# A change to a kernel

A Trainium2 kernel in raw Bass. Each change is traced through the code before it is run; then its result is given, and at the end why.

## The inputs

From the reference program:

~~~python
D_MODEL = 1024
BATCH = 1
SEQ = 256
DEPTH = 2
D_MLSTM = D_MODEL
N_MLSTM_HEADS = 4
MLSTM_HEAD_DIM = D_MLSTM // N_MLSTM_HEADS
D_CONV = D_MODEL
N_CONV_GROUPS = 8
D_MIX = D_MLSTM + D_CONV
D_IN_PROJ = 2 * D_MLSTM + 2 * D_CONV
MLSTM_CONV_K = 4
CONFORMER_CONV_K = 31
CHUNK = 128
D_FF = 4 * D_MODEL
N_ADA = 6
EPS = 1e-6
DEPTH_2 = 1
MEM_LEN = 256
RMS_EPS = 1e-6
NEG_INF = -1e30
FORCE = 1e6
POOL_WINDOWS = (2, 4, 8, 16)
POOL_GROUPS = len(POOL_WINDOWS)
POOL_GROUP_DIM = D_MODEL // 8
POOL_WIDTH = POOL_GROUPS * POOL_GROUP_DIM
NSA_HEADS = 16
NSA_KV_HEADS = 4
NSA_GROUP = NSA_HEADS // NSA_KV_HEADS
HEAD_DIM = 64
NSA_WIDTH = NSA_HEADS * HEAD_DIM
KV_WIDTH = NSA_KV_HEADS * HEAD_DIM
CMP_LEN = 32
CMP_STRIDE = 16
SEL_BLOCK = 64
N_SELECT = 16
WINDOW = 512
NSA_Q_BLOCK = 64
X_HEADS = 4
X_HEAD_DIM = 128
X_WIDTH = X_HEADS * X_HEAD_DIM
N_BUCKETS = 32
MAX_DISTANCE = 128
PEER_HEADS = 8
N_KEYS = 128
N_EXPERTS = N_KEYS * N_KEYS
PEER_QDIM = 256
PEER_HALF = PEER_QDIM // 2
def setup_inputs(seed=0):
    out = dict(first_inputs(seed))
    for name, value in second_inputs(seed + 1).items():
        if name != "x":
            out[name + "_2"] = value
    return out
def setup_inputs(seed=0):
    import zlib
    import numpy as np
    out = dict(_drawn_inputs(seed))
    spreads = {}
    factors = {'b_conv_m': 5.224,
     'g_mh': 3.716,
     'b_dw': 3.966,
     'g_cn': 2.967,
     'b_cn': 8.0,
     'pe_k_2': 64.0,
     'g_mem_2': 8.0,
     'g_ffn_2': 5.874,
     'rel_bias_2': 3.061,
     'pool_scale_2': 3.895}
    for name, (base, spread) in spreads.items():
        noise = np.random.default_rng([zlib.crc32(name.encode()), seed]).standard_normal(out[name].shape)
        drawn = base * np.exp(spread * noise) if base else spread * noise
        out[name] = __import__('jax').numpy.asarray(drawn.astype(out[name].dtype))
    for name, factor in factors.items():
        out[name] = (out[name] * factor).astype(out[name].dtype)
    return out
~~~

## The kernel

This version passes the check below. Parts that the changes do not touch are left out, as marked.

~~~python
from contextlib import ExitStack
import concourse.bass as bass
import numpy as np
from concourse import mybir
ALU = mybir.AluOpType
ACT = mybir.ActivationFunctionType
AX = mybir.AxisListType
F32 = mybir.dt.float32
U32 = mybir.dt.uint32
P = 128
T = 256
D = 1024
CT = D // P
# ... lines 14 to 16 left out
FF = 4 * D
# ... lines 18 to 21 left out
SLOT = 2048
# ... lines 23 to 30 left out
B_CONV_M, G_MH, B_DW, G_CN, B_CN = 80, 88, 96, 104, 112
# ... lines 32 to 36 left out
NCMP = (T - CMP_LEN) // CMP_STRIDE + 1
# ... lines 38 to 40 left out
PH, TOPK = 8, 16
# ... lines 42 to 45 left out
SLOTS = 2 * PH * TOPK
SINGLES = SLOTS - 8
GROUPS = [(m, BATCH) for m in range(0, SINGLES, BATCH)] + [(m, 1) for m in range(SINGLES, SLOTS)]
WEIGHED = {n: [] for n in range(SLOTS)}
# ... lines 50 to 55 left out
QUERY_AT = {h: 2 * TOPK * (h - AHEAD) + (8 if h > AHEAD else 20) if h >= AHEAD else 6 for h in range(1, PH)}
# ... lines 57 to 61 left out
RETRIEVED = {u: [TOPK * (u - AHEAD) + k for k in (3, 7, 11)] for u in range(4, 2 * PH)} | {1: [OPENING] * 3, 2: [22, 23, 24], 3: [27, 30, 33]}
# ... lines 63 to 89 left out
def job_columns(a, name, l, j):
# ... lines 91 to 96 left out
    if name in ("q0", "q1", "q2", "q3"):
        starts = [512 + 256 * int(name[1]) + HD * (r + 2 * hf) for r in range(2) for hf in range(2)]
# ... lines 99 to 118 left out
def lay_out(a):
# ... lines 120 to 123 left out
    ada = np.concatenate([a["w_ada"][l].T for l in range(DEPTH)]).reshape(DEPTH * ADA_TILES, P, D)
    out["ada_first"] = ada[:ADA_FIRST].reshape(2, PAIRS, P, D).transpose(1, 2, 0, 3)
    out["ada_rest"] = ada[ADA_FIRST:].reshape(-1, 2, P, D).transpose(0, 2, 1, 3)
# ... lines 127 to 138 left out
        for lo in (0, HD):
# ... lines 140 to 167 left out
def build_program(nc, a, out):
    ctx = ExitStack()
    with ctx:
# ... lines 171 to 188 left out
        ada_in = cut(2048 * ADA_BUFS).rearrange("p (b m d) -> p b m d", b=ADA_BUFS, d=D)
# ... lines 190 to 218 left out
        h_tok = piece(8192, 2048).rearrange("p (s d) -> p s d", s=2)
# ... lines 220 to 223 left out
        uv = [piece(lo, 2 * D) for lo in (18432, 22528, 6144, 14336, 16384, 4096, 12288, 20480, 24576, 10240, 26624)]
# ... lines 225 to 230 left out
        row_square = tmp[:, 2:4, :].rearrange("p c t -> p (c t)")
        aside = sb("aside", [P, SLOT + D])
        memT = aside[:, 0:SLOT].rearrange("p (c t) -> p c t", t=T)
        kxT = aside[:, SLOT:SLOT + D].rearrange("p (c t) -> p c t", t=T)
        g_fin = aside[:, SLOT:SLOT + D]
# ... lines 236 to 240 left out
        def small_piece(lo, n, rows=P):
# ... lines 242 to 268 left out
        ada_first = region[:, 0:16384].rearrange("p (j m d) -> p j m d", j=PAIRS, d=D)
# ... lines 270 to 292 left out
        mstat = sb("mstat", [P, 2, 2])
        warm = sb("warm", [P, 1])
        top_v = small_piece(0, 64).rearrange("p (c k) -> p c k", k=TOPK)
        top_i = small_piece(64, 64).bitcast(U32).rearrange("p (c k) -> p c k", k=TOPK)
        top_f = small_piece(128, 64).rearrange("p (c k) -> p c k", k=TOPK)
        best = small_piece(192, 32).rearrange("p (c k) -> p c k", k=TOPK)
        pos = small_piece(224, 32).bitcast(U32).rearrange("p (c k) -> p c k", k=TOPK)
# ... lines 300 to 304 left out
        gate = small_piece(704, 256).rearrange("p (u k) -> p u k", k=TOPK)
        gsum = sb("gsum", [P, 2 * PH])
        v_mean = gsum[:, 8:16]
        dots = small_piece(960, 256).rearrange("p (u k) -> p u k", k=TOPK)
        wgt = small_piece(1216, 256).rearrange("p (u k) -> p u k", k=TOPK)
        query_late = [aside[:, 0:SLOT], first[:, 0:SLOT], small_piece(1536, SLOT)]
        iota16 = sb("iota16", [P, TOPK])
        bias_dram = nc.dram_tensor("bias_dram", (P, NH, 512), F32, kind="Internal").ap()
        pj = [ctx.enter_context(nc.psum_tensor(f"pj{i}", [P, 2, T], F32)) for i in range(2)]
        st = ctx.enter_context(nc.psum_tensor("st", [P, CT, T], F32))
        ms = [ctx.enter_context(nc.psum_tensor(f"ms{i}", [P, 2, T], F32)) for i in range(2)]
        sems = {}
        def sem(name):
            if name not in sems:
                sems[name] = ctx.enter_context(nc.semaphore(name))
            return sems[name]
# ... lines 321 to 341 left out
                else:
                    banks += 2 if name == "mix" else 1
                if k == 0:
                    banks += 1 if g == "x" else 2 * (s + 1)
            banks += 1
        X_BANK = banks
        block = ctx.enter_context(nc.Block())
        @block.sync
        def _(sp):
            sp.dma_start(c_act, a["c"].partition_broadcast(P)).then_inc(sem("c_in"), 16)
            n = 0
            for what in EARLY:
                if what == "x":
                    sp.dma_start(xT[:, :, :], a["x_cols"]).then_inc(sem("x_in"), 16)
                elif what == "cols":
                    sp.dma_start(pc[:, :, :], a["cols"]).then_inc(sem("params_in"), 16)
                elif what == "ring":
                    sp.dma_start(ring[:, n, :], a["ring_w"][n]).then_inc(ring_full[n], 16)
                    n += 1
                else:
                    j = int(what[3:])
                    sp.dma_start(ada_first[:, j], a["ada_first"][j]).then_inc(sem(f"ada_first{j}"), 16)
            sp.wait_ge(sem("ada_used"), ADA_FIRST - 2)
            sp.dma_start(memtok, a["mem_2"][0].rearrange("(s p) d -> p s d", p=P)).then_inc(sem("mem_in"), 16)
            sp.dma_start(pc2[:, :], a["cols2"]).then_inc(sem("params2_in"), 16)
            sp.dma_start(pe_T[:, :, :], a["pe_cols"]).then_inc(sem("params2_in"), 16)
            def load_layer(l):
                if l:
                    sp.wait_ge(sem("head_done"), H * l)
                sp.dma_start(wqkv[:, :, :, :], a["wqkv"][l]).then_inc(sem("wqkv_in"), 16)
                sp.dma_start(wg[:, :, :], a["wg"][l]).then_inc(sem("wg_in"), 16)
                sp.wait_ge(sem("x_spread"), 2 * l + 1)
                sp.dma_start(wvT, a["wvT"][l].rearrange("p (c d) -> p c d", d=DH)).then_inc(sem("wg_in"), 16)
                sp.dma_start(bg[0:2 * H, :], a["b_gates"][l].rearrange("(g o) -> g o", o=1)).then_inc(sem("wg_in"), 16)
            for n, (name, l, j) in enumerate(jobs):
                if n >= RING:
                    sp.wait_ge(sem("slot_used"), n - RING + 1)
                    sp.dma_start(ring[:, n % RING, :], a["ring_w"][n]).then_inc(ring_full[n % RING], 16)
                if name == "w_in" and j == 3:
                    load_layer(l)
                elif name == "gm0":
                    sp.dma_start(query_late[0], a["query_late"][0]).then_inc(sem("late_in"), 16)
                elif name == "gm2":
                    sp.wait_ge(sem("x_ready"), 2 * DEPTH * CT)
                    sp.dma_start(query_late[1], a["query_late"][1]).then_inc(sem("late_in"), 16)
                elif name == "nsa_out3":
                    sp.wait_ge(sem("scores_kept"), 2 * G)
                    sp.wait_ge(sem("mix_kept"), 1)
                    sp.dma_start(query_late[2], a["query_late"][2]).then_inc(sem("late_in"), 16)
            sp.wait_ge(sem("scores_kept"), len(UNITS))
# ... lines 392 to 398 stand in the diff
        def _(pool):
            nc.gpsimd.memset(ident[:, :], 0.0).then_inc(sem("pool_c"), 1)
            nc.gpsimd.memset(causal[:, :, :], 0.0).then_inc(sem("pool_c"), 1)
            nc.gpsimd.memset(pick[:, :, :], 0.0).then_inc(sem("pool_c"), 1)
            nc.gpsimd.memset(to_row[:, :, :], 0.0)
            nc.gpsimd.memset(bg[:, :], 0.0)
            nc.gpsimd.memset(ones[:, :], 1.0)
            nc.gpsimd.memset(vwide[:, :], 0.0)
            nc.gpsimd.memset(eps_col[:, :], EPS)
            nc.gpsimd.memset(tiny_col[:, :], 1e-36)
            nc.gpsimd.memset(rows_at[:, :], 0.0)
            nc.gpsimd.memset(zrow[:, :], 0.0).then_inc(sem("pool_c"), 1)
            pool.wait_ge(sem("pool_c"), 4)
            nc.gpsimd.affine_select(out=ident[:, :], in_=ident[:, :], compare_op=ALU.not_equal, fill=1.0, base=0,
                                    pattern=[[-1, P]], channel_multiplier=1)
            nc.gpsimd.affine_select(out=causal[:, :, :], in_=causal[:, :, :], compare_op=ALU.is_ge, fill=NEG, base=0,
                                    pattern=[[-P, 2], [1, T]], channel_multiplier=-1)
            nc.gpsimd.affine_select(out=to_row[:, 0:CT - 1, :], in_=to_row[:, 0:CT - 1, :], compare_op=ALU.not_equal, fill=1.0, base=0,
                                    pattern=[[1, CT - 1], [-1, CT]], channel_multiplier=0)
            nc.gpsimd.affine_select(out=rows_at.rearrange("p (q c) -> p q c", q=2), in_=rows_at.rearrange("p (q c) -> p q c", q=2),
                                    compare_op=ALU.not_equal, fill=1.0, base=0, pattern=[[-1, 2], [-2, 32]], channel_multiplier=1)
            for n, at in enumerate((0, 40, 80, 120)):
                pool.wait_ge(sem("pool_c"), 4 + n)
                nc.gpsimd.affine_select(out=fold[:, :], in_=fold[:, :], compare_op=ALU.not_equal, fill=1.0, base=-at,
                                        pattern=[[-1, 2 * H]], channel_multiplier=1).then_inc(sem("pool_c"), 1)
            for n in range(4):
                i = nc.gpsimd.affine_select(out=pick[:, :, :], in_=pick[:, :, :], compare_op=ALU.not_equal, fill=1.0, base=-32 * n,
                                            pattern=[[-1, H], [0, P]], channel_multiplier=1)
                if n < 3:
                    i.then_inc(sem("pool_c"), 1)
                    pool.wait_ge(sem("pool_c"), 9 + n)
            i.then_inc(sem("consts"), 1)
            nc.gpsimd.memset(has[:, :], 1.0).then_inc(sem("pool_c"), 1)
            pool.wait_ge(sem("pool_c"), 12)
            nc.gpsimd.affine_select(out=has[:, :], in_=has[:, :], compare_op=ALU.is_ge, fill=0.0, base=-(CMP_LEN - 1),
                                    pattern=[[0, 1]], channel_multiplier=1)
            nc.gpsimd.iota(iota16[:, :], pattern=[[1, TOPK]], base=0, channel_multiplier=0,
                           allow_small_or_imprecise_dtypes=True).then_inc(sem("pool_c"), 1)
            pool.wait_ge(sem(f"ada_first{PAIRS - 1}"), 16)
            for n in range((DEPTH * ADA_TILES - ADA_FIRST) // 2):
                if n >= ADA_BUFS:
                    pool.wait_ge(sem("ada_used"), ADA_FIRST + 2 * (n - ADA_BUFS + 1))
                pool.dma_start(ada_in[:, n % ADA_BUFS], a["ada_rest"][n]).then_inc(sem(f"ada_full{n % ADA_BUFS}"), 16)
            pool.wait_ge(sem("head_done"), H * DEPTH)
            pool.dma_start(onehot[0:N_BUCKETS, :], a["onehot"]).then_inc(sem("bias_in"), 16)
            pool.dma_start(rel[0:N_BUCKETS, :], a["rel_bias_2"]).then_inc(sem("bias_in"), 16)
            pool.wait_ge(sem("mix_ready"), DEPTH * CT)
            pool.dma_start(wgn[:, :, :], a["wgn"]).then_inc(sem("wgn_in"), 16)
            pool.dma_start(wcmp[0], a["wcmp"][0]).then_inc(sem("wcmp_in"), 16)
# ... lines 448 to 471 left out
            for n in range(2 * PH * TOPK):
                if n == 0 or n == 8:
                    pool.wait_ge(sem("ids_ready"), n // 8 + 1)
                elif n % TOPK == 0:
                    pool.wait_ge(sem("ids_ready"), n // TOPK + 2)
# ... lines 477 to 486 left out
                if n >= NBUF:
                    pool.wait_ge(sem("v_used"), n - NBUF + 1)
                if n >= SLOTS - 2:
# ... lines 490 to 495 left out
            for hf in range(2):
                for n in range(SLOTS - 2, SLOTS):
                    pool.wait_ge(sem("v_used"), n - NBUF + (3 if hf else 1))
                    i = 2 * hf + n % 2
                    nc.gpsimd.indirect_dma_start(
                        out=uv[n % NBUF][:, D * hf:D * hf + D], out_offset=None, in_=halves,
                        in_offset=bass.IndirectOffsetOnAxis(ap=half_ids[:, i:i + 1], axis=0)).then_inc(sem(f"uv_row{n % NBUF + 2 * hf}"), 16)
        @block.tensor
        def _(pe):
# ... lines 505 to 855 left out
            for m in range(2):
# ... lines 857 to 861 left out
                if m == 0:
                    pe.wait_ge(sem("cmp_kept"), 1)
                    for n in range(2):
                        lo, hi = 32 * n, 32 * n + 2 * NCMP
                        t = nc.tensor.transpose(ms[1 - n][:, 0, lo:hi], cmp_rows[lo:hi, :], ident[lo:hi, lo:hi])
# ... lines 867 to 899 left out
            acc = st.rearrange("p c t -> p (c t)").rearrange("p (s d) -> p s d", s=2)
            def turn_residual(s, lo=0, hi=CT):
                pe.wait_ge(sem("scores_kept"), 8 + 2 * (1 - s))
                for c in range(lo, hi):
                    i = nc.tensor.matmul(acc[:, s, P * c:P * c + P], xT[:, c, P * s:P * s + P], ident[:, :], start=(c % 4 == 0), stop=False)
                if hi == CT:
# ... lines 906 to 922 left out
            def values(u):
# ... lines 924 to 935 left out
                halves = [b[HD * hf:HD * hf + HD, 0, :].rearrange("p (a t) -> p a t", a=2) for hf in range(2)]
                for m in range(2):
                    for j in range(s + 1):
                        for hf, o in enumerate(halves):
                            nc.tensor.matmul(o, v2[:, m, j, HD * g:HD * g + HD], probsT[:, m, j, hf:R:2, :], start=(m == 0 and j == 0), stop=False)
                for hf, o in enumerate(halves):
                    i = nc.tensor.matmul(o, vc[0:nb, gp, lo:lo + HD], pcmpT[0:nb, hf:R:2, :], start=False, stop=True)
# ... lines 943 to 981 left out
            def mix_out(s):
                for half in range(2):
                    pe.wait_ge(sem("merge_drained"), 9 + 2 * s + half)
                    for j in ((1, 2, 3, 0) if half else range(4)):
                        for k in range(4 * half, 4 * half + 4):
                            i = nc.tensor.matmul(acc[:, s, 256 * j:256 * j + 256], merged[:, k, P * s:P * s + P], w_o[j][:, k, :],
# ... lines 988 to 990 left out
            def open_sums(s):
                pe.wait_ge(sem("tok_ready"), 3 * s + 2)
                pe.wait_ge(sem("x_tok_kept"), s + 1)
                for hf in range(2):
                    i = nc.tensor.matmul(acc[:, s, 512 * hf:512 * hf + 512], ident[:, :], x_tok[:, s, 512 * hf:512 * hf + 512], start=True, stop=False)
                i.then_inc(sem("sums_open"), 1)
            def to_channels(s):
                for hf in range(2):
                    pe.wait_ge(sem("tok_ready"), 3 * s + hf + 1)
                    b = take_bank().rearrange("p a t -> p (a t)")
                    for c in range(4):
                        i = nc.tensor.transpose(b[:, P * c:P * c + P], h_tok[:, s, 512 * hf + P * c:512 * hf + P * c + P], ident[:, :])
                    i.then_inc(sem("tok_turned"), 1)
                    if s == 0 and hf == 0:
# ... lines 1005 to 1054 left out
            for m in range(2 * PH * TOPK):
                u, k = divmod(m, TOPK)
# ... lines 1057 to 1063 left out
                if m >= SLOTS - 2:
                    pe.wait_ge(sem(f"uv_row{m % NBUF + 2}"), 16 * (m // NBUF + 1))
                for hf in range(2):
                    i = nc.tensor.matmul(acc[:, u % 2, 512 * hf:512 * hf + 512], diag[:, m % NDIAG, :], uv[m % NBUF][:, D + 512 * hf:D + 512 * hf + 512],
                                         start=False, stop=(u >= 2 * PH - 2 and k == TOPK - 1))
                    if m == SLOTS - 1 and hf == 0:
                        i.then_inc(sem("v_used"), 1)
                i.then_inc(sem("v_used"), 1)
        @block.scalar
        def _(act):
            steps = 0
            def link(i):
                nonlocal steps
                steps += 1
                i.then_inc(sem("act_step"), 1)
                act.wait_ge(sem("act_step"), steps)
# ... lines 1080 to 1083 left out
            def std_x():
# ... lines 1085 to 1087 left out
                nc.scalar.activation(x_inv, x_pos, ACT.Sqrt, bias=eps_col[:, 0:1], scale=1.0 / D).then_inc(sem("x_std"), 1)
            def norm_pair(n):
                act.wait_ge(sem("sums_kept"), n + 1)
                nc.scalar.activation(y_inv, y_sum, ACT.Sqrt, bias=eps_col[:, 0:1], scale=1.0 / D).then_inc(sem("y_std"), 1)
                act.wait_ge(sem("y_inv_ready"), n + 1)
                for s in range(2):
                    i = nc.scalar.activation(y_diag[:, P * s:P * s + P], ident[:, :], ACT.Copy, scale=y_inv[:, s:s + 1])
# ... lines 1095 to 1099 left out
            for c in range(CT):
                nc.scalar.activation(tmp[:, c, :], xT[:, c, :], ACT.Square).then_inc(sem("x_squared"), 1)
# ... lines 1102 to 1126 left out
            def drain_y(l, which, c, job, other=None):
# ... lines 1128 to 1131 left out
                nc.scalar.activation(y[:, c, :], src, ACT.Copy, scale=mod_scale[:, l, which, c:c + 1]).then_inc(sem("y_kept"), 1)
                if c > 1:
                    act.wait_ge(sem("y_summed"), CT * n + c)
                nc.scalar.activation(y_sq if c else y_acc, src, ACT.Square).then_inc(sem("proj_drained"), 1)
                bank += 1
                act.wait_ge(sem("y_kept"), CT * n + c + 1)
                nc.scalar.activation(yg_sq if c else yg_acc, y[:, c, :], ACT.Square).then_inc(sem("y_squared"), 1)
            def drain_u(l, js, other=None):
                for j in js:
                    drain(U[:, 2 * j:2 * j + 2, :], ACT.Sigmoid if j >= 12 or 4 <= j < 8 else ACT.Copy, job=("w_in", l, j), other=other)
# ... lines 1142 to 1146 left out
            for l in range(DEPTH):
# ... lines 1148 to 1153 left out
                else:
                    drain_u(l, W_IN_ORDER[:4])
                    act.wait_ge(sem("mem_in"), 16)
                    for t in range(2):
                        link(nc.scalar.activation(mem_square, memtok[:, t, :], ACT.Square, accum_out=mstat[:, 0, t:t + 1]))
                    nc.scalar.activation(mstat[:, 1, :], mstat[:, 0, :], ACT.Sqrt, bias=eps_col[:, 0:1], scale=1.0 / D).then_inc(sem("mem_std"), 1)
                    drain_u(l, W_IN_ORDER[4:8])
                    act.wait_ge(sem("mem_scaled"), 1)
                    for t in range(2):
                        i = nc.scalar.activation(memtok[:, t, :], memtok[:, t, :], ACT.Copy, scale=mstat[:, 1, t:t + 1])
# ... lines 1164 to 1167 left out
                    for m in range(CT):
                        i = nc.scalar.activation(memT[:, m, :], st[:, m, :], ACT.Copy, scale=pc2[:, G_MEM2 + m:G_MEM2 + m + 1])
                    i.then_inc(sem("memT_ready"), 1)
                for hp in range(2):
                    for s in range(2):
                        qkv += 1
                        act.wait_ge(sem("qkv_made"), qkv)
                        for h in (2 * hp, 2 * hp + 1):
                            i = nc.scalar.activation(vtok[:, s, DH * h:DH * h + DH], pj[bank % 2][:, h % 2, :], ACT.Identity, accum_out=v_mean[:, H * s + h:H * s + h + 1])
# ... lines 1177 to 1180 left out
                link(nc.scalar.activation(v_mean, v_mean, ACT.Copy, scale=-1.0 / DH))
# ... lines 1182 to 1184 left out
                for h in range(H):
# ... lines 1186 to 1191 left out
                    if h:
                        drain(qT[:, 2 * h - 2:2 * h, :], ACT.Copy)
                drain(qT[:, 6:8, :], ACT.Copy)
                for h in range(H):
                    drain(kT[:, 2 * h:2 * h + 2, :], ACT.Copy)
# ... lines 1197 to 1200 left out
                link(nc.scalar.activation(fgr[:, 0, :], ms[0][0:H, 1, :], ACT.Copy))
                link(nc.scalar.activation(fgr[:, 1, :], fgr[:, 0, :], ACT.Abs))
                link(nc.scalar.activation(fgr[:, 1, :], fgr[:, 1, :], ACT.Exp, scale=-1.0))
# ... lines 1204 to 1212 left out
                nc.scalar.activation(en_rows, st[0:64, 5, :], ACT.Exp, scale=-1.0)
                for h in range(H):
# ... lines 1215 to 1219 left out
                    nc.scalar.activation(qT[:, 2 * h:2 * h + 2, :], st[:, 6:8, :], ACT.Square).then_inc(sem("hm_squared"), 1)
# ... lines 1221 to 1224 left out
                nc.scalar.activation(vrow, st[0:64, 2, :], ACT.Sqrt, bias=tiny_col[0:64, 0:1], scale=1.0 / DH).then_inc(sem("var_std"), 1)
                keep_mem("memv0" if l else "memk0", l, ms[1][:, 0, :]).then_inc(sem("mem_kept"), 1)
                for b in range(4):
                    act.wait_ge(sem("gn_centred"), 4 * l + b + 1)
                    nc.scalar.activation(tmp[:, 2 * b:2 * b + 2, :], U[:, 16 + 2 * b:18 + 2 * b, :], ACT.Square).then_inc(sem("gn_squared"), 1)
                act.wait_ge(sem("var_made"), 2 * l + 2)
                nc.scalar.activation(vwide[:, :], ms[0][:, 0, :], ACT.Sqrt, bias=eps_col[:, 0:1], scale=1.0 / P).then_inc(sem("var_std"), 1)
                for c in range(CT):
                    if c % 2 == 0:
                        act.wait_ge(sem("gn_scaled"), 4 * l + c // 2 + 1)
                    nc.scalar.activation(U[:, 16 + c, :], U[:, 16 + c, :], ACT.Silu, bias=pc[:, l, B_CN + c:B_CN + c + 1],
                                         scale=pc[:, l, G_CN + c:G_CN + c + 1]).then_inc(sem("mix_ready"), 1)
# ... lines 1237 to 1243 left out
                for j in range(16):
# ... lines 1245 to 1247 left out
                    nc.scalar.activation(link_dst, link_dst, ACT.Square).then_inc(sem("proj_drained"), 1)
# ... lines 1249 to 1256 left out
            def drain2(dst, name, func=ACT.Copy, shape=None):
# ... lines 1258 to 1267 left out
            def keep_keys(m, name):
                nonlocal bank
                act.wait_ge(sem("slot_used"), job_at[(name, 2, 0)] + 1)
                for hf in range(2):
                    lo = HD * hf
                    i = nc.scalar.copy(k2T[m][lo:lo + HD, hf:G:2, :], pj[bank_of()][lo:lo + HD, :, :])
# ... lines 1274 to 1280 left out
            act.sem_inc(sem("cmpT_kept"), 1)
# ... lines 1282 to 1294 left out
            for hf in range(2):
                lo = HD * hf
                nc.scalar.copy(cmpk[lo:lo + HD, hf:G:2, :], ms[1][lo:lo + HD, 0, 0:2 * NCMP].rearrange("p (g c) -> p g c", g=2))
# ... lines 1298 to 1306 left out
            def keep_fill(name):
# ... lines 1308 to 1311 left out
                elif name == "mix":
                    for m in range(2):
                        act.wait_ge(sem("mixed"), m + 1)
                        for k in range(2):
                            c = 2 * m + k
                            i = nc.scalar.activation(poolT[:, c, :], pj[bank_of()][:, k, :], ACT.Copy, scale=pc2[:, POOL_SC2 + c:POOL_SC2 + c + 1])
# ... lines 1318 to 1320 left out
                    act.sem_inc(sem("mix_kept"), 1)
# ... lines 1322 to 1325 left out
                else:
                    j = int(name[4:])
                    drain2(poolT[:, 2 * j:2 * j + 2, :], name)
                    if j == 1:
                        act.wait_ge(sem("proj_drained"), bank)
                        act.sem_inc(sem("pool_kept"), 1)
            def exponentials(u):
# ... lines 1333 to 1336 left out
                if g == "x":
                    for h in range(XH):
                        i = nc.scalar.activation(pb[:, 0, h, :], pb[:, 0, h, :], ACT.Exp, bias=sv[:, 0, 1, h:h + 1], accum_out=sv[:, 1, 1, h:h + 1])
                else:
                    nb = NCMP if s else NCMP // 2
                    for r in range(R):
                        nc.scalar.activation(pcmp[:, u % 2, r, 0:nb], pcmp[:, u % 2, r, 0:nb], ACT.Exp, bias=sv[:, 0, 0, r:r + 1], accum_out=sv[:, 1, 0, r:r + 1])
                        for m in range(2):
                            i = nc.scalar.activation(pb[:, m, r, 0:n], pb[:, m, r, 0:n], ACT.Exp, bias=sv[:, 0, 1 + m, r:r + 1], accum_out=sv[:, 1, 1 + m, r:r + 1])
                i.then_inc(sem("exp_done"), 1)
            exponentials(0)
            for u, (g, s) in enumerate(UNITS):
# ... lines 1349 to 1367 left out
                act.sem_inc(sem("turned_kept"), 1)
# ... lines 1369 to 1381 left out
                act.sem_inc(sem("o_kept"), 1)
            merged_banks += 2
            nc.scalar.activation(warm[:, :], eps_col[:, :], ACT.Sqrt)
            acc = st.rearrange("p c t -> p (c t)").rearrange("p (s d) -> p s d", s=2)
            def keep_query(j):
# ... lines 1387 to 1390 left out
                act.sem_inc(sem("proj_drained"), 1)
# ... lines 1392 to 1395 left out
            def gate_exp(u):
                act.wait_ge(sem("best_ready"), u + 1)
                if u < 2:
                    act.wait_ge(sem("tok_ready"), 3 * u + 3)
                nc.scalar.activation(gate[:, u, :], gate[:, u, :], ACT.Exp, scale=row_inv[:, u % 2:u % 2 + 1], accum_out=gsum[:, u:u + 1])
            def weigh(g):
                first, size = GROUPS[g]
                u, k = divmod(first, TOPK)
                act.wait_ge(sem("u_used"), first + size)
                nc.scalar.activation(wgt[:, u, k:k + size], dots[:, u, k:k + size], ACT.Gelu, scale=row_inv[:, u % 2:u % 2 + 1]).then_inc(sem("gelu_done"), 1)
            def diagonals(g):
                first, size = GROUPS[g]
                act.wait_ge(sem("wgt_ready"), g + 1)
                for m in range(first, first + size):
                    u, k = divmod(m, TOPK)
                    if m >= NDIAG:
                        act.wait_ge(sem("v_used"), m - NDIAG + 1)
                    nc.scalar.activation(diag[:, m % NDIAG, :], ident[:, :], ACT.Copy, scale=wgt[:, u, k:k + 1]).then_inc(sem("diag_ready"), 1)
            def root_of_rows(s):
                link(nc.scalar.activation(mstat[:, 1, s:s + 1], mstat[:, 1, s:s + 1], ACT.Identity, bias=eps_col[:, 0:1], scale=1.0 / D))
                nc.scalar.activation(mstat[:, 1, s:s + 1], mstat[:, 0, s:s + 1], ACT.Sqrt, bias=mstat[:, 1, s:s + 1], scale=1.0 / D).then_inc(sem("row_std"), 1)
            def keep_rows(s):
                act.wait_ge(sem("x_turned"), 2)
                nc.scalar.copy(x_tok[:, s, :], acc[:, s, :]).then_inc(sem("x_tok_kept"), 1)
            for s in range(2):
                act.wait_ge(sem("acc_made"), 1 + 4 * s)
                link(nc.scalar.activation(row_square, acc[:, s, 512:D], ACT.Square, accum_out=mstat[:, 1, s:s + 1]))
                act.sem_inc(sem("row_std"), 1)
                for hf in range(2):
                    act.wait_ge(sem("tok_turned"), 2 * s + hf + 1)
                    nc.scalar.copy(hT[:, 4 * hf:4 * hf + 4, P * s:P * s + P], pj[bank_of()][:, :, :].rearrange("p a t -> p (a t)").rearrange("p (c t) -> p c t", t=P)).then_inc(sem("hp_ready"), 1)
                    act.wait_ge(sem("hp_ready"), 2 * s + hf + 1)
                    act.sem_inc(sem("proj_drained"), 1)
                    bank += 1
                act.wait_ge(sem("tok_ready"), 3 * s + 2)
                link(nc.scalar.activation(row_square, acc[:, s, 0:512], ACT.Square, accum_out=mstat[:, 0, s:s + 1]))
                if s:
                    keep_rows(1)
                    diagonals(0)
                else:
                    root_of_rows(0)
                act.wait_ge(sem("query0_made"), s + 1)
                nc.scalar.copy(qpT[:, 0:2, P * s:P * s + P], pj[bank_of()][:, :, 0:P]).then_inc(sem("qp_kept"), 1)
                act.wait_ge(sem("qp_kept"), s + 1)
                act.sem_inc(sem("proj_drained"), 1)
                bank += 1
                if s == 0:
                    keep_rows(0)
                    merged_banks += 2
                    gate_exp(0)
                    for g in range(EARLY_GROUPS):
                        weigh(g)
            act.wait_ge(sem("sub_scores"), 2)
            nc.scalar.copy(s_sb[:, 0, 2:4, :], ms[0][:, 1, :].rearrange("p (q t) -> p q t", q=2)).then_inc(sem("sub_scores_kept"), 1)
            def final_std(s):
                act.wait_ge(sem("v_used"), (2 * PH - 1 + s) * TOPK)
                link(nc.scalar.activation(h_tok[:, s, :], acc[:, s, :], ACT.Square, accum_out=mstat[:, 0, s:s + 1]))
                nc.scalar.activation(mstat[:, 1, s:s + 1], mstat[:, 0, s:s + 1], ACT.Sqrt, bias=eps_col[:, 0:1], scale=1.0 / D).then_inc(sem("row_std"), 1)
            for g in range(1, EARLY_GROUPS):
                diagonals(g)
            for u in range(2 * PH):
                if u:
                    gate_exp(u)
                for g, (first, size) in enumerate(GROUPS):
                    if first // TOPK != u:
                        continue
                    if g < EARLY_GROUPS:
                        continue
                    weigh(g)
                    diagonals(g)
                    if g == EARLY_GROUPS:
                        root_of_rows(1)
                    for head in range(1, PH):
                        if first + size == QUERY_KEPT[head]:
                            keep_query(head)
                        elif first + size == SCORES_KEPT[head]:
                            keep_scores(head)
                    if u == 2 * PH - 1 and (first + size) % TOPK == 6:
                        final_std(0)
# ... lines 1475 to 1485 stand in the diff
            invs = 0
            def count(i):
                nonlocal steps
                steps += 1
                i.then_inc(sem("dve_step"), 1)
                return steps
            def link(i):
                dve.wait_ge(sem("dve_step"), count(i))
            def link_to(i, name, value):
                i.then_inc(sem(name), 1)
                dve.wait_ge(sem(name), value)
            def keep_x_sum():
                nonlocal invs
                invs += 1
                link_to(nc.vector.tensor_scalar(x_pos, x_sum, 0.0, None, ALU.max), "x_sum_kept", invs)
            def invert_x():
                dve.wait_ge(sem("x_std"), invs)
                link(nc.vector.reciprocal(x_inv, x_inv))
                for s in range(2):
                    i = nc.vector.tensor_scalar(x_diag[:, P * s:P * s + P], ident[:, :], x_inv[:, s:s + 1], None, ALU.mult)
                i.then_inc(sem("x_diag_ready"), 1)
            def over_channels(t):
                return t.unsqueeze(1).broadcast_to([P, CT, T])
            def col(l, at, c):
                return pc[:, l, at + c:at + c + 1]
            def pre_norm(l, which, c):
                if c == 0:
                    dve.wait_ge(sem("x_spread"), 2 * l + which + 1)
                nc.vector.scalar_tensor_tensor(hT[:, c, :], xT[:, c, :], mod_scale[:, l, which, c:c + 1], ms[1][:, 0, :],
                                               ALU.mult, ALU.mult).then_inc(sem("h_scaled"), 1)
            def gain_norm_mix(c):
                if c == 0:
                    dve.wait_ge(sem("x_spread"), 2 * DEPTH + 1)
                nc.vector.scalar_tensor_tensor(hT[:, c, :], xT[:, c, :], pc2[:, G_MIX2 + c:G_MIX2 + c + 1], ms[1][:, 0, :],
                                               ALU.mult, ALU.mult).then_inc(sem("h_ready"), 1)
            def sum_pair(n, between=None):
                for c in range(CT):
                    dve.wait_ge(sem("y_kept"), CT * n + c + 1)
                    if c:
                        dve.wait_ge(sem("y_summed"), CT * n + c)
                    i = nc.vector.tensor_tensor(xy if c else xy_acc, xT[:, c, :], y[:, c, :], ALU.mult)
                    if 0 < c < CT - 1:
                        made = count(i)
                        dve.wait_ge(sem("y_squared"), CT * n + c + 1)
                        nc.vector.tensor_tensor(y_acc, y_acc, y_sq, ALU.add)
                        nc.vector.tensor_tensor(yg_acc, yg_acc, yg_sq, ALU.add)
                        dve.wait_ge(sem("dve_step"), made)
                        i = nc.vector.tensor_tensor(xy_acc, xy_acc, xy, ALU.add)
                    i.then_inc(sem("y_summed"), 1)
                    if between:
                        between(c)
            def norm_pair(n, then):
                dve.wait_ge(sem("sums_made"), n + 1)
                link(nc.vector.tensor_copy(sums[:, 2:8], ms[0][:, 0, 0:6]))
                link_to(nc.vector.tensor_tensor(sums[:, 2:8], sums[:, 2:8], ms[0][:, 0, 6:12], ALU.add), "sums_kept", n + 1)
                dve.wait_ge(sem("y_std"), n + 1)
                link_to(nc.vector.reciprocal(y_inv, y_inv), "y_inv_ready", n + 1)
# ... lines 1543 to 1608 left out
            def invert_mem():
                dve.wait_ge(sem("mem_std"), 1)
                nc.vector.reciprocal(mstat[:, 1, :], mstat[:, 1, :]).then_inc(sem("mem_scaled"), 1)
            def modulation(l, first, last_col, kinds):
# ... lines 1613 to 1618 left out
                dve.sem_inc(sem("mod_kept"), 1)
# ... lines 1620 to 1637 left out
            dve.sem_inc(sem("mod_kept"), 1)
            dve.wait_ge(sem("pool_c"), 13)
            for l in range(DEPTH):
# ... lines 1641 to 1680 left out
                nc.vector.reciprocal(vrow, vrow).then_inc(sem("var_inverse"), 1)
# ... lines 1682 to 1700 left out
                nc.vector.reciprocal(vwide[:, :], vwide[:, :]).then_inc(sem("var_inverse"), 1)
# ... lines 1702 to 1722 left out
            for m in range(2):
                for g in range(2):
                    for hf in range(2):
                        src = cmpT[:, m, g, 16 * hf:16 * hf + 16 * NCMP].rearrange("p (c i) -> p c i", i=16)
                        i = nc.vector.tensor_tensor(blk[:, m, g, :, 16 * hf:16 * hf + 16], src,
                                                    pe_T[:, m, 16 * hf:16 * hf + 16].unsqueeze(1).broadcast_to([P, NCMP, 16]), ALU.add)
            i.then_inc(sem("blk_ready"), 1)
            def both_halves(k):
                for hf in range(2):
                    lo, other = HD * hf, HD * (1 - hf)
                    i = nc.vector.tensor_copy(k[other:other + HD, hf:G:2, :], k[lo:lo + HD, hf:G:2, :])
# ... lines 1734 to 1756 left out
            def scaled_scores(u):
# ... lines 1758 to 1763 left out
                if g == "x":
                    link(nc.vector.tensor_scalar(pb[:, 0], st[:, 0:R, :], float(P) ** -0.5, None, ALU.mult))
                    dve.sem_inc(sem("scores_kept"), 1)
# ... lines 1767 to 1776 left out
                dve.sem_inc(sem("scores_kept"), 1)
# ... lines 1778 to 1782 left out
            def probabilities(u):
# ... lines 1784 to 1787 left out
                if g == "x":
                    link(nc.vector.reciprocal(sv[:, 2, 1, :], sv[:, 1, 1, :]))
# ... lines 1790 to 1792 left out
                link(nc.vector.reciprocal(sv[:, 2], sv[:, 1]))
# ... lines 1794 to 1843 left out
            acc = st.rearrange("p c t -> p (c t)").rearrange("p (s d) -> p s d", s=2)
            dve.wait_ge(sem("g_ffn_in"), 16)
            def norm_tokens(s):
                dve.wait_ge(sem("acc_made"), 1 + 4 * s)
                for hf in range(2):
                    if hf:
                        dve.wait_ge(sem("row_std"), 2 * s + 1)
                    lo = 512 * hf
                    nc.vector.tensor_tensor(h_tok[:, s, lo:lo + 512], acc[:, s, lo:lo + 512], g_ffn[:, lo:lo + 512], ALU.mult).then_inc(sem("tok_ready"), 1)
            def invert_row(s):
                dve.wait_ge(sem("row_std"), 2 * s + 2)
                nc.vector.reciprocal(row_inv[:, s:s + 1], mstat[:, 1, s:s + 1]).then_inc(sem("tok_ready"), 1)
# ... lines 1856 to 1866 left out
            def ids_of(u, at, n, wide=TOPK):
                h, t = divmod(u, 2)
                tf = top_f[:, 2 * t:2 * t + 2, 0:wide]
                lo, hi = TOPK * t + at, TOPK * t + at + n
                nc.vector.tensor_single_scalar(half[:, 0, lo:hi], pos[:, t, at:at + n], 4 if wide == TOPK else 3, ALU.logical_shift_right)
                link(nc.vector.tensor_single_scalar(half[:, 1, lo:hi], pos[:, t, at:at + n], wide - 1, ALU.bitwise_and))
                link(nc.vector.tensor_copy(half_f[:, :, lo:hi], half[:, :, lo:hi]))
                e = (eq[:, 512 * t:512 * t + 2 * wide * n] if u else cand[:, 1, 0:2 * wide * n]).rearrange("p (q k j) -> p q k j", q=2, j=wide)
                for q in range(2):
                    i = nc.vector.tensor_tensor(e[:, q], half_f[:, q, lo:hi].unsqueeze(2).broadcast_to([P, n, wide]),
# ... lines 1877 to 1879 left out
                link(nc.vector.tensor_reduce(part[:, :, lo:hi], e, AX.X, ALU.add))
                nc.vector.scalar_tensor_tensor(ids[:, TOPK * u + at:TOPK * u + at + n], part[:, 0, lo:hi], float(P), part[:, 1, lo:hi],
                                               ALU.mult, ALU.add).then_inc(sem("ids_ready"), 1)
            def retrieve_ids(u):
                h, t = divmod(u, 2)
                nc.vector.tensor_copy(top_f[:, 2 * t:2 * t + 2], top_i[:, 2 * t:2 * t + 2])
                ids_of(u, 0, TOPK)
                if u == 2 * PH - 1:
                    dve.wait_ge(sem("ids_ready"), 2 * PH + 1)
                    link(nc.vector.tensor_scalar(half_ids[:, 0:2], ids[:, SLOTS - 2:SLOTS], 2.0, None, ALU.mult))
                    nc.vector.tensor_scalar(half_ids[:, 2:4], half_ids[:, 0:2], 1.0, None, ALU.add).then_inc(sem("ids_ready"), 1)
            def pair_sums(u):
                t = u % 2
                tv = top_v[:, 2 * t:2 * t + 2]
                link(nc.vector.tensor_tensor(cand[:, t, :].rearrange("p (i j) -> p i j", i=TOPK), tv[:, 0, :].unsqueeze(2).broadcast_to([P, TOPK, TOPK]),
                                             tv[:, 1, :].unsqueeze(1).broadcast_to([P, TOPK, TOPK]), ALU.add))
            def gate_of(u):
                t = u % 2
                link(nc.vector.tensor_scalar(gate[:, u, :], best[:, t, :], best[:, t, 0:1], None, ALU.subtract))
                dve.sem_inc(sem("best_ready"), 1)
            norm_tokens(0)
            dve.wait_ge(sem("sub_scores"), 1)
            scores0 = ms[0][:, 0, :].rearrange("p (q t) -> p q t", q=2)
            for c in range(2):
                i = nc.vector.max(top_v[:, c, 0:8], scores0[:, c, :])
            link(i)
            for c in range(2):
                nc.vector.max_index(top_i[:, c, 0:8], top_v[:, c, 0:8], scores0[:, c, :])
            grid = cand[:, 0, 0:64]
            link(nc.vector.tensor_tensor(grid.rearrange("p (i j) -> p i j", i=8), top_v[:, 0, 0:8].unsqueeze(2).broadcast_to([P, 8, 8]),
                                         top_v[:, 1, 0:8].unsqueeze(1).broadcast_to([P, 8, 8]), ALU.add))
            nc.vector.tensor_copy(top_f[:, 0:2, 0:8], top_i[:, 0:2, 0:8])
            link(nc.vector.max(best[:, 0, 0:8], grid))
            link(nc.vector.max_index(pos[:, 0, 0:8], best[:, 0, 0:8], grid))
            ids_of(0, 0, 8, 8)
            merge_x(1, 0)
            for c in range(2):
                i = nc.vector.match_replace(s_sb[:, 0, c, :], top_v[:, c, 0:8], scores0[:, c, :], -3.0e38)
            link_to(i, "sub_scores_kept", 1)
            for c in range(2):
                i = nc.vector.max(top_v[:, c, 8:16], s_sb[:, 0, c, :])
            link(i)
            for c in range(2):
                i = nc.vector.max_index(top_i[:, c, 8:16], top_v[:, c, 8:16], s_sb[:, 0, c, :])
            link(i)
            nc.vector.tensor_copy(top_f[:, 0:2, 8:16], top_i[:, 0:2, 8:16])
            pair_sums(0)
            link(nc.vector.match_replace(cand[:, 0, :], best[:, 0, 0:8], cand[:, 0, :], -3.0e38))
            link(nc.vector.max(best[:, 0, 8:16], cand[:, 0, :]))
            link(nc.vector.max_index(pos[:, 0, 8:16], best[:, 0, 8:16], cand[:, 0, :]))
            gate_of(0)
# ... lines 1931 to 1941 stand in the diff
                row = uv[n % NBUF][:, 0:D]
                nc.vector.tensor_tensor_reduce(row, row, h_tok[:, u % 2, :], 1.0, 0.0, ALU.mult, ALU.add, dots[:, u, k:k + 1]).then_inc(sem("u_used"), 1)
            def weights_of(g):
                first, size = GROUPS[g]
                u, k = divmod(first, TOPK)
                dve.wait_ge(sem("gelu_done"), g + 1)
                if k == 0:
                    link(nc.vector.reciprocal(gsum[:, u:u + 1], gsum[:, u:u + 1]))
                nc.vector.scalar_tensor_tensor(wgt[:, u, k:k + size], wgt[:, u, k:k + size], gsum[:, u:u + 1], gate[:, u, k:k + size],
                                               ALU.mult, ALU.mult).then_inc(sem("wgt_ready"), 1)
            for n in range(SLOTS):
                if n == 4:
                    norm_tokens(1)
                for coming in range(1, 2 * PH):
                    tops, pairs, numbers = RETRIEVED[coming]
                    if n == tops:
                        retrieve_tops(coming)
                        if n == OPENING:
                            weights_of(EARLY_GROUPS)
                    if n == pairs:
                        retrieve_pairs(coming)
                    if n == numbers:
                        retrieve_ids(coming)
                if n == OPENING:
                    invert_row(1)
# ... lines 1967 to 1976 stand in the diff
    from concourse.bass_utils import run_bass_kernel_spmd as _run
    nc = _bacc.Bacc("TRN2", target_bir_lowering=False, num_devices=1, dynamic_dma_scratch_size=4096)
    arrays, aps = {}, {}
    dist = _np.arange(256)
    large = 16 + (_np.log(_np.maximum(dist, 1) / 16.0) / _np.log(128 / 16.0) * 16).astype(_np.int64)
    bucket = _np.where(dist < 16, dist, _np.minimum(large, N_BUCKETS - 1))
    onehot = _np.zeros((N_BUCKETS, 512), _np.float32)
    onehot[bucket, 255 - dist] = 1.0
    t = _np.arange(T)
    rcount = _np.stack([1.0 / _np.minimum(t + 1, w) for w in POOL_WINDOWS]).astype(_np.float32)
    laid = lay_out({name: _np.asarray(v) for name, v in inputs.items()})
    for name, v in list(laid.items()) + [("onehot", onehot), ("rcount", rcount)]:
        v = _np.ascontiguousarray(v)
        arrays[f"in_{name}"] = v
        aps[name] = nc.dram_tensor(f"in_{name}", v.shape, mybir.dt.from_np(v.dtype), kind="ExternalInput").ap()
    out = nc.dram_tensor("out_0", (1, T, D), F32, kind="ExternalOutput").ap()
    build_program(nc, aps, out)
    r = _run(nc, [arrays], core_ids=[0])
    return r.results[0]["out_0"]
~~~

## The check

Each version is built for the chip and then run in the instruction-level simulator with its race detector on. The run must end, and the outputs must be finite and agree with the reference within bounds. A version can fail by a data race, a semaphore race, a deadlock, NaN or inf, wrong values, a read of memory that it has not written, or a refusal by the build. The simulator fills memory that was never written with NaN and refuses most reads of bytes that still belong to an earlier tile.

## Change 1, to the kernel above

~~~diff
--- before.py
+++ after.py
@@ -392,7 +392,10 @@
             sp.dma_start(g_fin, a["g_final_2"].partition_broadcast(P)).then_inc(sem("late_in"), 16)
             sp.wait_ge(sem("u_used"), SLOTS)
             for n, (s, lo, hi) in enumerate(((0, 0, D), (1, 0, 512), (1, 512, D))):
-                sp.wait_ge(sem("out_ready"), n + 1)
+                if n < 2:
+                    sp.wait_ge(sem("out_ready"), n + 1)
+                else:
+                    sp.wait_ge(sem("last_ready"), 1)
                 sp.dma_start(out[0, P * s:P * s + P, lo:hi], h_tok[:, s, lo:hi]).then_inc(sem("out_done"), 16)
             sp.wait_ge(sem("out_done"), 48)
         @block.gpsimd
@@ -1475,11 +1478,13 @@
             nc.scalar.activation(gsum[:, 0:1], eps_col[:, :], ACT.Sqrt)
             act.wait_ge(sem("out_ready"), 1)
             act.wait_ge(sem("v_used"), SLOTS)
-            link(nc.scalar.activation(h_tok[:, 1, 0:512], acc[:, 1, 0:512], ACT.Square, accum_out=mstat[:, 0, 0:1]))
+            link(nc.scalar.activation(row_square, acc[:, 1, 0:512], ACT.Square, accum_out=mstat[:, 0, 0:1]))
             link(nc.scalar.activation(mstat[:, 1, 0:1], mstat[:, 0, 0:1], ACT.Identity, bias=eps_col[:, 0:1], scale=1.0 / D))
             act.wait_ge(sem("v_used"), SLOTS + 1)
-            link(nc.scalar.activation(h_tok[:, 1, 512:D], acc[:, 1, 512:D], ACT.Square, accum_out=mstat[:, 0, 1:2]))
+            link(nc.scalar.activation(row_square, acc[:, 1, 512:D], ACT.Square, accum_out=mstat[:, 0, 1:2]))
             nc.scalar.activation(mstat[:, 1, 1:2], mstat[:, 0, 1:2], ACT.Sqrt, bias=mstat[:, 1, 0:1], scale=1.0 / D).then_inc(sem("row_std"), 1)
+            act.wait_ge(sem("tok_ready"), 7)
+            nc.scalar.activation(h_tok[:, 1, 512:D], h_tok[:, 1, 512:D], ACT.Copy, scale=mstat[:, 1, 1:2]).then_inc(sem("last_ready"), 1)
         @block.vector
         def _(dve):
             steps = 0
@@ -1931,11 +1936,19 @@
             ids_of(0, 8, 8)
             merge_x(1, 1)
             invert_row(0)
-            def final_norm(s):
-                dve.wait_ge(sem("row_std"), s + 5)
-                link(nc.vector.reciprocal(mstat[:, 1, s:s + 1], mstat[:, 1, s:s + 1]))
-                for lo, hi in ((0, D),) if s == 0 else ((0, 512), (512, D)):
-                    nc.vector.scalar_tensor_tensor(h_tok[:, s, lo:hi], acc[:, s, lo:hi], mstat[:, 1, s:s + 1], g_fin[:, lo:hi], ALU.mult, ALU.mult).then_inc(sem("out_ready"), 1)
+            def final_norm_early():
+                dve.wait_ge(sem("row_std"), 5)
+                link(nc.vector.reciprocal(mstat[:, 1, 0:1], mstat[:, 1, 0:1]))
+                nc.vector.scalar_tensor_tensor(h_tok[:, 0, :], acc[:, 0, :], mstat[:, 1, 0:1], g_fin, ALU.mult, ALU.mult).then_inc(sem("out_ready"), 1)
+            def final_norm_late():
+                for hf in range(2):
+                    lo = 512 * hf
+                    dve.wait_ge(sem("v_used"), SLOTS + hf)
+                    i = nc.vector.tensor_tensor(h_tok[:, 1, lo:lo + 512], acc[:, 1, lo:lo + 512], g_fin[:, lo:lo + 512], ALU.mult)
+                link(i)
+                dve.wait_ge(sem("row_std"), 6)
+                link_to(nc.vector.reciprocal(mstat[:, 1, 1:2], mstat[:, 1, 1:2]), "tok_ready", 7)
+                nc.vector.tensor_scalar(h_tok[:, 1, 0:512], h_tok[:, 1, 0:512], mstat[:, 1, 1:2], None, ALU.mult).then_inc(sem("out_ready"), 1)
             def dot(n):
                 u, k = divmod(n, TOPK)
                 dve.wait_ge(sem(f"uv_row{n % NBUF}"), 16 * (n // NBUF + 1))
@@ -1967,10 +1980,10 @@
                 dot(n)
                 for g, first, size in WEIGHED[n]:
                     weights_of(g)
-                if n == SLOTS - TOPK + 11:
+                if n == SLOTS - TOPK + 8:
                     dve.wait_ge(sem("late_in"), 64)
-                    final_norm(0)
-            final_norm(1)
+                    final_norm_early()
+            final_norm_late()
 def kernel(**inputs):
     import numpy as _np
     import concourse.bacc as _bacc
~~~

### Trace

1. The hunks.
- Sync queue: the third output DMA (`h_tok[:, 1, 512:D]`) waits on new `last_ready` >= 1 in place of `out_ready` >= 3.
- ScalarE tail: both Square outputs move from `h_tok[:, 1, ...]` to `row_square`. A new Copy scales `h_tok[:, 1, 512:D]` in place by `mstat[:, 1, 1:2]` after `tok_ready` >= 7 and increments `last_ready`.
- VectorE: `final_norm` splits into `final_norm_early` (the old s = 0 case) and `final_norm_late`. The late one reads `acc[:, 1, lo:lo + 512]` after `v_used` >= SLOTS + hf, writes `h_tok[:, 1]`, inverts `mstat[:, 1, 1:2]` with a seventh `tok_ready`, and scales the first half.
- VectorE loop: the early norm moves from n = 251 to n = 248.

2. Constants. PH = 8 and TOPK = 16 give SLOTS = 256 and SINGLES = 248. Groups from slot 248 on have size 1. `st` is [128, 8, 256] fp32, 8 KiB per partition, four banks. `acc[:, s]` is 1024 fp32, so `acc[:, 1, 0:512]` is the third bank of `st` and `acc[:, 1, 512:D]` the fourth, each over all 128 partitions.

3. Counts of `v_used`. TensorE increments once per m, on the hf = 1 matmul, and once more at `if m == SLOTS - 1 and hf == 0`. After m = 0 the value is 1, after m = 128 it is 129, and after m = 254 it is 255. The hf = 0 matmul of m = 255 makes 256 and the hf = 1 matmul makes 257. The Trainium skill, "TensorE: Matmul & The Clock Gate", states that matmuls start and end in program order. So 256 means the third bank is final and 257 means the fourth is. The new waits on `SLOTS + hf` = 256 and 257 therefore cover the TensorE writes for each VectorE read.

4. Does moving the early norm to n = 248 close a cycle? `final_norm_early` waits for `row_std` >= 5.
- Increments 1 to 4 come from `act.sem_inc(sem("row_std"), 1)` for s = 0, `root_of_rows(0)`, the same `sem_inc` for s = 1, and `root_of_rows(1)`.
- The fifth comes from `final_std(0)`, issued at u = 15 when `(first + size) % TOPK == 6`, which needs a group ending at slot 246. BATCH is left out; with SINGLES = 248 a value of 2 fits.
- At that point ScalarE has needed `u_used` >= 246 and `wgt_ready` for the group ending at 246. `final_std(0)` also waits for `v_used` >= 15 × 16 = 240.
- VectorE at n = 248 has issued dots 0 to 248, so `u_used` reaches 249.
- Whether `weights_of` for that group has been issued by n = 248 depends on WEIGHED, filled in lines 50 to 55, which are left out. No deadlock is shown by the printed lines.

The `late_in` >= 64 wait needs four DMAs, the last issued after `scores_kept` reaches `len(UNITS)`, well before the tail. `h_tok[:, 0]` is last read by dot 239 (u = 14), ahead of `final_std(0)` through `u_used`.

5. Counts of `tok_ready`. `norm_tokens` gives two per s and `invert_row` one per s, six in all. The new `link_to(..., "tok_ready", 7)` makes the seventh, which agrees with both waits on 7. Only VectorE increments it, and the reciprocal comes after `row_std` >= 6, so no other increment can meet the wait.

6. The reads of the third bank, `acc[:, 1, 0:512]`. ScalarE runs:
`act.wait_ge(sem("out_ready"), 1)`
`act.wait_ge(sem("v_used"), SLOTS)`
`link(nc.scalar.activation(row_square, acc[:, 1, 0:512], ACT.Square, ...))`
VectorE, at hf = 0, runs:
`dve.wait_ge(sem("v_used"), SLOTS + hf)`
`nc.vector.tensor_tensor(h_tok[:, 1, 0:512], acc[:, 1, 0:512], g_fin[:, 0:512], ALU.mult)`

Does anything put one read after the other?
- The removed `final_norm(1)` began with `dve.wait_ge(sem("row_std"), 6)`. That held every VectorE read of `acc[:, 1]` until the last Sqrt, and through `link` until both Squares had finished. In the new code that wait stands after the two products.
- ScalarE's wait on `out_ready` >= 1 orders it only after `final_norm_early` at n = 248. It says nothing about `final_norm_late`.
- VectorE waits on `gelu_done` in `weights_of`. The last Gelu precedes the tail Squares on the ScalarE queue, so it gives no order after them.
- The value 256 depends on the last `diagonals`, which follows VectorE's last `weights_of`. Both engines have thus finished their loops and stand at the same wait when the hf = 0 matmul of m = 255 completes.

One increment releases both reads of one bank, all four quadrants.

7. Is read against read a fault? The Trainium skill, "PSUM — Partial Sum Buffer", states that two engines on one bank and quadrant at once raise `PSUM_COLLISION`. It includes a ScalarE read with a VectorE read, and says colliding readers mostly get wrong data. The passing code keeps this pair apart elsewhere. `norm_tokens` reads the low half while ScalarE squares `acc[:, s, 512:D]`, waits for `row_std` >= 2s + 1 before the high half, and ScalarE waits for `tok_ready` >= 3s + 2 before the low half. The new tail has no such handshake, so this is an unordered bank conflict.

8. The fourth bank repeats it. ScalarE waits for `v_used` >= 257 and squares `acc[:, 1, 512:D]`. VectorE waits for 257 and multiplies the same columns. Neither waits on the other until `row_std` >= 6, after the product.

9. `row_square` is `tmp[:, 2:4, :]`, 512 fp32, matching the 512 columns. It is only written here, and `link` separates the two writes. Whether `tmp` overlaps a `uv` buffer is decided in left-out lines. The first of these writes comes at `v_used` = 256, when only the last row's value half is still being read.

10. `h_tok[:, 1]` and `mstat`.
- The products overwrite the operand of dots 240 to 255 on the same engine. They follow `v_used` >= 256, which descends from `u_used` >= 256 through `weigh`, `weights_of` and `diagonals`.
- `link(i)` completes the second product before the reciprocal, so ScalarE's Copy after `tok_ready` >= 7 sees the scaled high half and the inverted scalar.
- The VectorE `tensor_scalar` touches only the low half, disjoint from the Copy.
- `mstat[:, 1, 0:1]` is rewritten by ScalarE only after `out_ready` >= 1.
- The arithmetic is acc × g_fin × inverse root, as before.

11. The output DMAs. `out_ready` reaches 1 from the early norm and 2 from the `tensor_scalar`; `last_ready` reaches 1 from the Copy. ScalarE's wait on `out_ready` >= 1 cannot be met by the second increment, which descends from its own Sqrt. `out_done` still totals 48.

12. Weighing. The counts close, and the operands are legal: each `tensor_tensor` takes one PSUM input, and the outputs are in SBUF. The deadlock question of step 4 rests on unseen lines and is not shown. The fault certain on every schedule is the pair of unordered ScalarE and VectorE reads of the third bank at `v_used` = 256, then of the fourth at 257. The forecast is a failure as a PSUM bank conflict, reported as a data race.

Verdict before the run: it fails with a data race (chance of passing: 17 in 100).

### Result

The version failed with a data race.

~~~text
PsumBankConflict: PSUM bank conflict (core 0): Activation READ(st) and the earlier DVE READ(st) both use PSUM bank 4, partitions 0-31, and nothing orders them: the earlier instruction is DVE instruction #2395 and engine Activation is only synchronized with DVE instructions through #2394.
Prior Instruction I-12691 : DVE TensorTensor wait:S[v_used]>=256 out=[dt.float32@region_set+9216:[[32768, 128], [1, 512]]] in=[dt.float32@st_set+1024:[[2048, 128], [1, 512]], dt.float32@aside_set+2048:[[3072, 128], [1, 512]]] op=AluOpType.mult 
Current Instruction I-8856 : ACT Activation wait:S[v_used]>=256 out=[dt.float32@tmp_set+512:[[2048, 128], [1, 512]], dt.float32@mstat_set:[[4, 128], [1, 1]]] in=[dt.float32@st_set+1024:[[2048, 128], [1, 512]], 0, 1, 0] func=ActivationFunctionType.Square  update:S[act_step]++1
~~~

## Trying a fix

Step 6 found it: DVE #2395, the `tensor_tensor` on `acc[:, 1, 0:512]`, and ScalarE's first tail Square both wait only for `v_used` >= 256, while Activation is synchronized through #2394. Bank 4 is the third of `st`. Step 8's pair needs the same Square-before-product handshake.

~~~diff
--- before.py
+++ after.py
@@ -1480,7 +1480,9 @@
             act.wait_ge(sem("v_used"), SLOTS)
             link(nc.scalar.activation(row_square, acc[:, 1, 0:512], ACT.Square, accum_out=mstat[:, 0, 0:1]))
+            act.sem_inc(sem("row_std"), 1)
             link(nc.scalar.activation(mstat[:, 1, 0:1], mstat[:, 0, 0:1], ACT.Identity, bias=eps_col[:, 0:1], scale=1.0 / D))
             act.wait_ge(sem("v_used"), SLOTS + 1)
             link(nc.scalar.activation(row_square, acc[:, 1, 512:D], ACT.Square, accum_out=mstat[:, 0, 1:2]))
+            act.sem_inc(sem("row_std"), 1)
             nc.scalar.activation(mstat[:, 1, 1:2], mstat[:, 0, 1:2], ACT.Sqrt, bias=mstat[:, 1, 0:1], scale=1.0 / D).then_inc(sem("row_std"), 1)
             act.wait_ge(sem("tok_ready"), 7)
@@ -1945,7 +1947,8 @@
                     lo = 512 * hf
                     dve.wait_ge(sem("v_used"), SLOTS + hf)
+                    dve.wait_ge(sem("row_std"), 6 + hf)
                     i = nc.vector.tensor_tensor(h_tok[:, 1, lo:lo + 512], acc[:, 1, lo:lo + 512], g_fin[:, lo:lo + 512], ALU.mult)
                 link(i)
-                dve.wait_ge(sem("row_std"), 6)
+                dve.wait_ge(sem("row_std"), 8)
                 link_to(nc.vector.reciprocal(mstat[:, 1, 1:2], mstat[:, 1, 1:2]), "tok_ready", 7)
                 nc.vector.tensor_scalar(h_tok[:, 1, 0:512], h_tok[:, 1, 0:512], mstat[:, 1, 1:2], None, ALU.mult).then_inc(sem("out_ready"), 1)
~~~

Each Square is linked before its `row_std` increment, so the products at 6 and 7 follow the reads of their banks. The final Sqrt makes 8, which the reciprocal awaits. The fifth increment is ordered before the sixth through `out_ready` >= 1. ScalarE waits for nothing from the late norm until `tok_ready` >= 7, so no cycle appears. The remaining risk is another fault in the tail, such as a left-out view of `tmp`, that the first message hid. Chance of passing: 90 in 100.

The patched version passed the check.

The run confirms that the version as patched passes, not on a chip. The patch cures both conflicts and keeps the early norm, the split scaling and `last_ready`. It gives up running each product beside the Square of its own half, the overlap that was the fault. The pair on `acc[:, 1, 512:D]` was not tested alone. "Both wait only for `v_used` >= 256" is false for ScalarE, which also has `act.wait_ge(sem("out_ready"), 1)`; that gives no order against the late product.

## Why change 1 failed

The rule is in the Trainium skill, "PSUM — Partial Sum Buffer": two engines must not access one bank and quadrant at once, read against read included. Before the change, `dve.wait_ge(sem("row_std"), s + 5)` stood ahead of both VectorE reads of `acc[:, 1]`; the change put that wait behind the products.

By that page, a chip raises `PSUM_COLLISION` where two such reads overlap in time, and colliding readers mostly get wrong data (not run).

The trace in hindsight. Steps 6 and 7 decided it and hold: the first named both reads and their shared release at `v_used` = 256, the second supplied the rule. Step 8's conflict at 257 was not shown by the first run, and the patched version orders that pair too. Step 4 rested on left-out WEIGHED and a guessed BATCH; the message shows that VectorE got past n = 248 and reached `final_norm_late`, and the patched version ran to its end. Step 9 rested on left-out layout lines; the patched version keeps both `row_square` writes and passes.

To carry over. When a change moves one engine's access to PSUM, or a wait that stood before it, list every access by another engine, read or write, to the same bank and 32-partition quadrants, and check that one of each such pair is ordered after the other's completion. A shared wait on the matmul's semaphore orders both after the producer, not against each other.
